# A change to a kernel

A Trainium2 kernel in raw Bass. Each change is traced through the code before it is run; then its result is given, and at the end why.

## The inputs

From the reference program:

~~~python
D_MODEL = 1024
BATCH = 1
SEQ = 256
DEPTH = 2
DIFF_HEADS = 4
DIFF_HEAD_DIM = 64
DIFF_V_DIM = 2 * DIFF_HEAD_DIM
DIFF_WIDTH = DIFF_HEADS * DIFF_V_DIM
WIN_HEADS = 8
WIN_KV_HEADS = 2
WIN_GROUP = WIN_HEADS // WIN_KV_HEADS
WIN_HEAD_DIM = 64
WIN_WIDTH = WIN_HEADS * WIN_HEAD_DIM
WINDOW = 128
BLOCK = 128
REL_BUCKETS = 32
REL_MAX_DIST = 128
TOTAL_HEADS = DIFF_HEADS + WIN_HEADS
C_DQ = DIFF_HEADS * 2 * DIFF_HEAD_DIM
C_DK = DIFF_HEADS * 2 * DIFF_HEAD_DIM
C_DV = DIFF_WIDTH
C_WQ = WIN_WIDTH
C_WK = WIN_KV_HEADS * WIN_HEAD_DIM
C_WV = WIN_KV_HEADS * WIN_HEAD_DIM
C_GATE = 2 * D_MODEL
IN_COLS = C_DQ + C_DK + C_DV + C_WQ + C_WK + C_WV + C_GATE
IN_SPLITS = (C_DQ, C_DQ + C_DK, C_DQ + C_DK + C_DV, C_DQ + C_DK + C_DV + C_WQ,
             C_DQ + C_DK + C_DV + C_WQ + C_WK, C_DQ + C_DK + C_DV + C_WQ + C_WK + C_WV)
N_GROUPS = 4
EXPERTS_PER_GROUP = 8
N_EXPERTS = N_GROUPS * EXPERTS_PER_GROUP
TOP_K = 2
EXPERT_HIDDEN = 512
MOE_BLOCK = 128
RMS_EPS = 1e-6
def setup_inputs(seed: int = 0) -> dict:
    key = jax.random.key(seed)
    ks = jax.random.split(key, 20)
    def nrm(k, shape, s):
        return jax.random.normal(k, shape, jnp.float32) * s
    L, D, F, E = DEPTH, D_MODEL, EXPERT_HIDDEN, N_EXPERTS
    return {
        'x': nrm(ks[0], (BATCH, SEQ, D), 1.0),
        'w_in': nrm(ks[1], (L, D, IN_COLS), D ** -0.5),
        'diff_lambda': nrm(ks[2], (L, 4, DIFF_HEAD_DIM), 0.1),
        'diff_subln': 1.0 + nrm(ks[3], (L, DIFF_V_DIM), 0.02),
        'win_sink': nrm(ks[4], (L, WIN_HEADS), 0.5),
        'w_branch_diff': nrm(ks[5], (L, DIFF_WIDTH, D), DIFF_WIDTH ** -0.5),
        'w_branch_win': nrm(ks[6], (L, WIN_WIDTH, D), WIN_WIDTH ** -0.5),
        'w_out': nrm(ks[7], (L, D, D), D ** -0.5),
        'rel_bias': nrm(ks[8], (REL_BUCKETS, TOTAL_HEADS), 0.5),
        'norm_mix': 1.0 + nrm(ks[9], (L, D), 0.02),
        'norm_ffn': 1.0 + nrm(ks[10], (L, D), 0.02),
        'w_router_group': nrm(ks[11], (L, D, N_GROUPS), D ** -0.5),
        'b_router_group': nrm(ks[12], (L, N_GROUPS), 0.01),
        'w_router_expert': nrm(ks[13], (L, D, E), D ** -0.5),
        'b_router_expert': nrm(ks[14], (L, E), 0.01),
        'w_exp_gate': nrm(ks[15], (L, E, D, F), D ** -0.5),
        'w_exp_up': nrm(ks[16], (L, E, D, F), D ** -0.5),
        'w_exp_down': nrm(ks[17], (L, E, F, D), F ** -0.5),
        'norm_final': 1.0 + nrm(ks[18], (D,), 0.02),
    }
def setup_inputs(seed=0):
    import zlib
    import numpy as np
    out = dict(_drawn_inputs(seed))
    spreads = {}
    factors = {'win_sink': 8.0, 'b_router_group': 2.926, 'norm_final': 8.506, 'b_router_expert': 3.342}
    for name, (base, spread) in spreads.items():
        noise = np.random.default_rng([zlib.crc32(name.encode()), seed]).standard_normal(out[name].shape)
        drawn = base * np.exp(spread * noise) if base else spread * noise
        out[name] = __import__('jax').numpy.asarray(drawn.astype(out[name].dtype))
    for name, factor in factors.items():
        out[name] = (out[name] * factor).astype(out[name].dtype)
    return out
~~~

## The kernel

This version passes the check below. Parts that the changes do not touch are left out, as marked.

~~~python
import math
from contextlib import ExitStack
import concourse.bass as bass
import numpy as np
from concourse import mybir
F32 = mybir.dt.float32
I32 = mybir.dt.int32
U32 = mybir.dt.uint32
ALU = mybir.AluOpType
ACT = mybir.ActivationFunctionType
AX = mybir.AxisListType
P = 128
DEPTH, S, D = 2, 256, 1024
TT = S // P
KD = D // P
DH, WH, KVH, HD = 4, 8, 2, 64
DW = DH * 2 * HD
WINDOW, BUCKETS = 128, 32
HEADS = DH + WH
GROUPS, PER_GROUP = 4, 8
E = GROUPS * PER_GROUP
F = 512
KF = F // P
SCALE = HD ** -0.5
EPS = 1e-6
NEG = -1e30
C_DQ, C_DK, C_DV, C_WQ = 0, DW, 2 * DW, 3 * DW
C_WKV = 4 * DW
C_GATE = C_WKV + 2 * KVH * HD
IN_COLS = C_GATE + 2 * D
REL = 2 * S - 1
SPAN = 3 * P
RING = 6
UNITS_MIX = 12
QUAD = 4
QUADS = E // QUAD
TURNS_MIX = UNITS_MIX // RING
TURNS_QUAD = 3 * QUAD // RING
TURNS_FIRST = 1
LATE_TURNS = 2
TURNS_LAYER = TURNS_MIX + TURNS_FIRST + TURNS_QUAD * (QUADS - 1)
UNIT = KD * 512
SLOTS = 32
ROUNDS = S // SLOTS
ITEMS = DH + WH // 2
GATE_TILES = 2 * KD
RG = 8
RW = RG + E
X_LOADED = 3
QKV_OUT = 17
EARLY = 15
QKV_ACT = (QKV_OUT + 1) // 2
QKV_DVE = QKV_OUT // 2
ADDS_MIX = 2 * TT
ADDS_LAYER = ADDS_MIX + QUADS * 2 * TT
DVE_STEPS_MIX = 53
T_ID, T_TRI, T_ONES, T_IOTA = 0, P, 2 * P, 3 * P
T_GROUP = T_IOTA + S
T_LI = T_GROUP + E
T_OMLI = T_LI + DEPTH
T_W = T_OMLI + DEPTH
def lambda_init(layer):
    return 0.8 - 0.6 * math.exp(-0.3 * layer)
def shape_tables():
    t = np.zeros((P, T_W), np.float32)
    i = np.arange(P)
    t[i, T_ID + i] = 1.0
    t[:, T_TRI:T_TRI + P] = i[:, None] < i[None, :]
    t[:, T_ONES:T_ONES + P] = 1.0
    t[:, T_IOTA:T_IOTA + S] = 1 + np.arange(S)
    t[:, T_GROUP:T_GROUP + E] = 1 + np.arange(E) // PER_GROUP
    for layer in range(DEPTH):
        t[:, T_LI + layer] = lambda_init(layer)
        t[:, T_OMLI + layer] = 1.0 - lambda_init(layer)
    hot = np.zeros((BUCKETS + 1, REL), np.float32)
    half, exact = BUCKETS // 2, BUCKETS // 4
# ... lines 77 to 90 left out
def build(nc, A, out):
    ds = bass.ds
    with ExitStack() as ctx:
        def sb(name, shape, dt=F32):
            return ctx.enter_context(nc.sbuf_tensor(name, shape, dt))
        def pb(name, shape):
            return ctx.enter_context(nc.psum_tensor(name, shape, F32))
        def sem(name):
            return ctx.enter_context(nc.semaphore(name))
        ring = sb("ring", [P, RING, 8, 512])
        late = sb("late", [P, 2 * UNIT + HEADS * SPAN])
        tab = sb("tab", [P, T_W])
        gain_mix = sb("gain_mix", [P, D])
        gain_ffn = sb("gain_ffn", [P, D])
        sub_g = sb("sub_g", [P, DEPTH])
        sinks = sb("sinks", [P, DEPTH, WH])
        lam2 = sb("lam2", [P, DEPTH, 2])
        neg_lam = sb("neg_lam", [P, DEPTH])
        w_r = sb("w_r", [P, DEPTH, KD, RW])
        b_r = sb("b_r", [P, DEPTH, RW])
        relx = sb("relx", [BUCKETS + 1, HEADS])
        eps_c = sb("eps_c", [P, 1])
        warm = sb("warm", [P, 1])
        x = sb("x", [P, TT, D])
        h = sb("h", [P, TT, D])
        hT = sb("hT", [P, KD, S])
        ss = sb("ss", [P, TT])
        rs = sb("rs", [P, TT])
        kdup = sb("kdup", [P, KVH, S])
        wv = sb("wv", [P, TT, KVH * HD])
# ... lines 121 to 124 left out
        sinkexp = sb("sinkexp", [P, 2, 4])
        rec = sb("rec", [P, 2, 4])
        lg = sb("lg", [P, TT, RW])
        masked = sb("masked", [P, TT, E])
# ... lines 129 to 140 left out
        def view(name, tensor, start, shape, rows=P):
            pattern = "p " + " ".join("abcd"[:len(tensor.shape) - 1]) + " -> p (" + " ".join("abcd"[:len(tensor.shape) - 1]) + ")"
            flat = tensor[...].rearrange(pattern) if len(tensor.shape) > 2 else tensor[...]
            flat = flat[0:rows, start:start + math.prod(shape)]
            if len(shape) == 1:
                return flat
            names = "abcd"[:len(shape)]
            return flat.rearrange("p (" + " ".join(names) + ") -> p " + " ".join(names),
                                  **dict(zip(names, shape)))
# ... lines 150 to 163 left out
        junk = (view("junk_mix", hT, 0, (D,)), view("junk_ffn", gates, g2, (D,)))
        lamp = view("lamp", late, UNIT // 2 + DH * S, (DEPTH, 4, HD))
        xg = view("xg", gates, 0, (KD, P))
        ys = view("ys", gates, D, (D,))
# ... lines 168 to 177 left out
        o_wsel = view("o_wsel", gates, g2 + 1728, (TT, SLOTS))
        ident = tab[:, T_ID:T_ID + P]
        tri = tab[:, T_TRI:T_TRI + P]
        ones = tab[:, T_ONES:T_ONES + P]
        iota = tab[:, T_IOTA:T_IOTA + S]
        hot = gates[:, 0, :, :].rearrange("p a b -> p (a b)")[0:BUCKETS + 1, 0:REL]
        f_sb = gates[:, 0, :, :].rearrange("p a b -> p (a b)")[0:HEADS, 1024:1024 + REL]
# ... lines 185 to 188 left out
        scratch = nc.dram_tensor("bias_scratch", (HEADS, 2 * S), F32)
        bias_src_in = sem("bias_src_in")
        tab_in = sem("tab_in")
        const_in = sem("const_in")
        x_in = [sem(f"x_in{t}") for t in range(TT)]
        slot_in = [sem(f"slot_in{i}") for i in range(RING)]
        late_in = [sem(f"late_in_{n}") for n in ("gate", "up", "down")]
        gu_free = sem("gu_free")
        down_free = sem("down_free")
        norm_step = sem("norm_step")
        wkv_in = sem("wkv_in")
        gain_mix_in = sem("gain_mix_in")
        gain_ffn_in = sem("gain_ffn_in")
        gain_free = sem("gain_free")
        bias_row = sem("bias_row")
        bias_row_sb = sem("bias_row_sb")
        bias_out = sem("bias_out")
        bias_in = sem("bias_in")
        lam_sums = sem("lam_sums")
        lam_exp = sem("lam_exp")
        pre_step = sem("pre_step")
        eps_ready = sem("eps_ready")
        x_added = sem("x_added")
        squared = sem("squared")
        root_ready = sem("root_ready")
        h_ready = sem("h_ready")
        hT_psum = sem("hT_psum")
        hT_act = sem("hT_act")
        hT_dve = sem("hT_dve")
        proj_done = sem("proj_done")
        proj_act = sem("proj_act")
        proj_dve = sem("proj_dve")
        gates_ready = sem("gates_ready")
# ... lines 222 to 273 left out
        def fl(a, pair):
            return a[:, 2 * pair:2 * pair + 2, :].rearrange("p a b -> p (a b)")
        def kn(s):
            return ring[:, s, :, :]
        def kw(s):
            return ring[:, s, :, :].rearrange("p k n -> p (k n)").rearrange("p (k n) -> p k n", k=KF)
        BIAS_SRC, CONSTS = 3, 4
        block = ctx.enter_context(nc.Block())
        @block.sync
        def _(sp):
            for t in range(TT):
                sp.dma_start(x[:, t, :], A["x"].rearrange("b (t p) d -> p (b t) d", p=P)[:, t, :]).then_inc(x_in[t], 16)
            MIX_PROJ = QKV_OUT + GATE_TILES
            proj_last = [4, 8, 13, QKV_OUT] + [QKV_OUT + 4 * (i + 1) for i in range(4)]
            with sp.Fori(0, DEPTH) as l:
                def expert(index, where, i):
                    name = ("w_exp_gate", "w_exp_up", "w_exp_down")[i]
                    s = 3 * where + i
                    if where == 2:
                        dst, arrives = (late_down if i == 2 else late_gu[:, i, :, :]), late_in[i]
                    else:
                        dst, arrives = (kw(s) if i == 2 else kn(s)), slot_in[s]
                    order = "o (k p) n -> p (o k) n" if i == 2 else "o (p k) n -> p (o k) n"
                    return sp.dma_start(dst, A[name].rearrange("l e a b -> (l e) a b")[
                        ds(index, 1), :, :].rearrange(order, p=P)).then_inc(arrives, 16)
                sp.wait_ge(gain_free, l * 2 + 1)
                sp.dma_start(gain_mix[:, :], A["norm_mix"][ds(l, 1), :].broadcast_to((P, D))).then_inc(gain_mix_in, 16)
                sp.wait_ge(tab_in, 16)
                sp.wait_ge(bias_src_in, 16 * BIAS_SRC)
                cols = [C_DQ, C_DK, C_DV, C_WQ] + [C_GATE + 512 * i for i in range(4)]
                for u, c in enumerate(cols):
                    if u < RING:
                        sp.wait_ge(down_free if u % 3 == 2 else gu_free, l * E + (u // 3 + 1))
                        sp.sem_inc(sp_marks, 1)
                    else:
                        sp.wait_ge(proj_done, l * MIX_PROJ + proj_last[u - RING])
                    sp.dma_start(kn(u % RING), A["w_in"][ds(l, 1), :, c:c + 512].rearrange(
                        "o (k p) n -> p (o k) n", p=P)).then_inc(slot_in[u % RING], 16)
                    if u == 1:
                        sp.dma_start(wkv[:, :, :], A["w_in"][ds(l, 1), :, C_WKV:C_GATE].rearrange(
                            "o (k p) n -> p (o k) n", p=P)).then_inc(wkv_in, 16)
                    if u == 3:
                        sp.dma_start(gain_ffn[:, :], A["norm_ffn"][ds(l, 1), :].broadcast_to((P, D))).then_inc(gain_ffn_in, 16)
                for u, name in ((8, "w_branch_diff"), (9, "w_branch_win")):
                    sp.wait_ge(proj_done, l * MIX_PROJ + proj_last[u - RING])
                    sp.dma_start(kw(u % RING), A[name][ds(l, 1), :, :].rearrange(
                        "o (k p) n -> p (o k) n", p=P)).then_inc(slot_in[u % RING], 16)
                for u, c in ((10, 0), (11, 512)):
                    sp.wait_ge(proj_done, l * MIX_PROJ + proj_last[u - RING])
                    sp.dma_start(kn(u % RING), A["w_out"][ds(l, 1), :, c:c + 512].rearrange(
                        "o (k p) n -> p (o k) n", p=P)).then_inc(slot_in[u % RING], 16)
                sp.wait_ge(proj_done, l * MIX_PROJ + proj_last[6])
# ... lines 326 to 349 left out
                with sp.Fori(0, E // 2 - 3) as pair:
                    for odd in range(2):
# ... lines 352 to 358 left out
                        expert(index, odd, 2)
            sp.wait_ge(gain_free, DEPTH * 2 + 1)
            sp.dma_start(gain_mix[:, :], A["norm_final"].unsqueeze(0).broadcast_to((P, D))).then_inc(gain_mix_in, 16)
            out_v = out.rearrange("b (t p) d -> p (b t) d", p=P)
            for t in range(TT):
                sp.wait_ge(h_ready, DEPTH * (2 * TT) + t + 1)
                sp.dma_start(out_v[:, t, :], h[:, t, :]).then_inc(y_out, 16)
            sp.wait_ge(y_out, TT * 16)
        @block.gpsimd
        def _(pool):
            pool.memset(eps_c[:, :], EPS).then_inc(eps_ready, 1)
            pool.memset(w_r[:, :, :, GROUPS:RG], 0.0).then_inc(router_pad, 1)
            pool.memset(b_r[:, :, GROUPS:RG], NEG).then_inc(router_pad, 1)
            pool.dma_start(lamp[:, :, :, :],
                           A["diff_lambda"].unsqueeze(0).broadcast_to((P, DEPTH, 4, HD))).then_inc(const_in, 16)
            pool.dma_start(sub_g[:, :], A["diff_subln"].rearrange("l p -> p l"), allow_slow_non_contiguous=True).then_inc(const_in, 16)
            pool.dma_start(sinks[:, :, :], A["win_sink"].unsqueeze(0).broadcast_to((P, DEPTH, WH))).then_inc(const_in, 16)
            pool.dma_start(b_r[:, :, RG:RW],
                           A["b_router_expert"].unsqueeze(0).broadcast_to((P, DEPTH, E))).then_inc(const_in, 16)
            pool.wait_ge(bias_row_sb, 1)
            pool.dma_start(scratch.ap()[:, 0:REL], f_sb).then_inc(bias_out, 16)
            pool.wait_ge(bias_out, 16)
            spread = bass.AP(scratch, 0, [[1, P], [2 * S, HEADS], [1, SPAN]])
            pool.dma_start(bias_t[:, :, :], spread).then_inc(bias_in, 16)
            for l in range(DEPTH):
                pool.dma_start(w_r[:, l, :, 0:GROUPS],
                               A["w_router_group"][l].rearrange("(p k) n -> p k n", p=P)).then_inc(router_in, 16)
                pool.dma_start(w_r[:, l, :, RG:RW],
                               A["w_router_expert"][l].rearrange("(p k) n -> p k n", p=P)).then_inc(router_in, 16)
            pool.dma_start(b_r[:, :, 0:GROUPS],
                           A["b_router_group"].unsqueeze(0).broadcast_to((P, DEPTH, GROUPS))).then_inc(router_in, 16)
            for l in range(1, DEPTH):
                pool.wait_ge(proj_done, l * (QKV_OUT + GATE_TILES) + 1)
                pool.dma_start(bias_t[:, :, :], spread).then_inc(bias_in, 16)
        @block.tensor
        def _(pe):
            pe.wait_ge(bias_src_in, 16 * BIAS_SRC)
            pe.matmul(psA[0:HEADS, 0, 0:REL], relx[:, :], hot, start=True, stop=True).then_inc(bias_row, 1)
            pe.wait_ge(tab_in, 16)
            def transposes(l, norm, t):
                pe.wait_ge(h_ready, l * (2 * TT) + (norm * TT + t + 1))
                dst = psT if t == 0 else psO
                for b in range(2):
                    for k in range(4):
                        i = pe.transpose(dst[:, b, k * P:(k + 1) * P], h[:, t, (4 * b + k) * P:(4 * b + k + 1) * P], ident)
                    i.then_inc(hT_psum, 1)
            def hT_copied(l, norm, t):
                pe.wait_ge(hT_act, l * (2 * TT) + (norm * TT + t + 1))
                pe.wait_ge(hT_dve, l * (2 * TT) + (norm * TT + t + 1))
            def proj_bank_free(l, n):
                m = n - 2
                if m < 0:
                    return
                if m < QKV_OUT and m % 2:
                    pe.wait_ge(proj_dve, l * QKV_DVE + (m // 2 + 1))
                else:
                    done = m // 2 + 1 if m < QKV_OUT else QKV_ACT + m - QKV_OUT + 1
                    pe.wait_ge(proj_act, l * (QKV_ACT + GATE_TILES) + done)
            def slot_loaded(l, u):
                pe.wait_ge(slot_in[u % RING], l * (16 * TURNS_LAYER) + 16 * (u // RING + 1))
            def feature_tile(l, n, w):
                proj_bank_free(l, n)
                for k in range(KD):
                    i = pe.matmul(psA[:, n % 2, 0:S], w[:, k, :], hT[:, k, :], start=(k == 0), stop=(k == KD - 1))
                return i.then_inc(proj_done, 1)
            def token_tile(l, n, t, w, width):
                proj_bank_free(l, n)
                for k in range(KD):
                    i = pe.matmul(psA[:, n % 2, 0:width], hT[:, k, t * P:(t + 1) * P], w[:, k, :],
                                  start=(k == 0), stop=(k == KD - 1))
                return i.then_inc(proj_done, 1)
# ... lines 430 to 442 left out
            def turn_weights(l, i):
                pe.wait_ge(a_ready, l * ITEMS + (i + 1))
                if i:
                    pe.wait_ge(aT_ready, l * ITEMS + i)
                comps = 1 if i < DH else 2
                for c in range(comps):
                    for kt in range(TT):
                        for qt in range(TT):
                            m = pe.transpose(psT[:, c, kt * S + qt * P:kt * S + (qt + 1) * P],
                                             p_s[:, i % 2, c, qt, kt * P:(kt + 1) * P], ident)
                m.then_inc(aT_psum, 1)
# ... lines 454 to 467 left out
            def sum_squares(l, pair):
                pe.wait_ge(o_squared, l * DH + 2 * pair + 2)
                if pair:
                    pe.wait_ge(oss_read, l + 1)
                pe.matmul(psO[:, 1, :], ones, fl(osq, pair), start=True, stop=True).then_inc(oss_done, 1)
            def expert_up(x_cols, gu):
                for k in range(KD):
                    for g in range(4):
                        m = pe.matmul(psT[SLOTS * g:SLOTS * (g + 1), 0, 0:2 * P], x_cols(k),
                                      gu[:, :, k, g * P:(g + 1) * P], start=(k == 0), stop=(k == KD - 1))
                return m
            def expert_down(dn):
                for j in range(KF):
                    for g in range(4):
                        m = pe.matmul(psT[SLOTS * g:SLOTS * (g + 1), 1, 0:S], hidT[:, SLOTS * j:SLOTS * (j + 1)],
                                      dn[:, j, g * S:(g + 1) * S], start=(j == 0), stop=(j == KF - 1))
                return m
            over = pe.alloc_register("over_rounds_pe")
            pe.reg_mov(over, 0)
            with pe.Fori(0, DEPTH) as l:
# ... lines 488 to 546 left out
                def wout(t, half):
                    slot_loaded(l, 10 + half)
                    if t:
                        pe.wait_ge(x_added, l * ADDS_LAYER + (X_LOADED + half + 1))
                    for k in range(KD):
                        m = pe.matmul(psS[:, half, :], mT[:, k, t * P:(t + 1) * P], kn((10 + half) % RING)[:, k, :],
                                      start=(k == 0), stop=(k == KD - 1))
                    m.then_inc(wout_done, 1)
                def router(t, ks):
                    hT_copied(l, 1, t)
                    for k in ks:
                        m = pe.matmul(psA[:, t, 0:RW], hT[:, k, t * P:(t + 1) * P],
                                      w_r[:, ds(l, 1), k, :].rearrange("p o n -> p (o n)"), start=(k == 0), stop=(k == KD - 1))
                    if k == KD - 1:
                        m.then_inc(logits_done, 1)
                pe.wait_ge(m_ready, l * KD + KD)
                pe.wait_ge(router_in, 16 * (2 * DEPTH + 1))
                pe.wait_ge(router_pad, 2)
                wout(0, 0)
# ... lines 566 to 676 left out
        def _(act):
            def square_row(l, norm, t, added):
                act.wait_ge(x_added, added + 2 * t)
                act.activation(junk[norm], x[:, t, :], ACT.Square, accum_out=ss[:, t:t + 1]).then_inc(squared, 1)
                act.wait_ge(squared, l * (2 * TT) + (norm * TT + t + 1))
                act.activation(rs[:, t:t + 1], ss[:, t:t + 1], ACT.Sqrt, bias=eps_c[:, :], scale=1.0 / D).then_inc(root_ready, 1)
            def copy_hT(l, norm, t):
                act.wait_ge(hT_psum, l * 8 + (norm * 4 + 2 * t + 1))
                src = psT if t == 0 else psO
                act.activation(hT[:, 0:4, t * P:(t + 1) * P], src[:, 0, :].rearrange("p (k s) -> p k s", k=4),
                               ACT.Copy).then_inc(hT_act, 1)
            def exps(l, i):
                act.wait_ge(max_ready, l * ITEMS + (i + 1))
                b = i % 2
                for c in range(2):
                    for t in range(TT):
                        n = 2 * c + t
                        m = act.activation(p_s[:, b, c, t, :], p_s[:, b, c, t, :], ACT.Exp, bias=nmx[:, b, n:n + 1],
                                           accum_out=sums[:, b, n:n + 1])
                if i >= DH:
                    hd = 2 * (i - DH)
                    for c in range(2):
                        m = act.activation(sinkexp[:, b, 2 * c:2 * c + 2], nmx[:, b, 2 * c:2 * c + 2], ACT.Exp,
                                           bias=sinks[:, ds(l, 1), hd + c])
                m.then_inc(p_ready, 1)
            act.dma_start(tab[:, :], A["tables"]).then_inc(tab_in, 16)
            act.dma_start(hot, A["hot"]).then_inc(bias_src_in, 16)
            act.dma_start(relx[0:BUCKETS, :], A["rel_bias"]).then_inc(bias_src_in, 16)
            act.dma_start(relx[BUCKETS:BUCKETS + 1, :], A["window_row"]).then_inc(bias_src_in, 16)
            act.wait_ge(eps_ready, 1)
            act.activation(warm[:, :], eps_c[:, :], ACT.Sqrt)
            for t in range(TT):
                act.wait_ge(x_in[t], 16)
                act.sem_inc(x_added, 1 + t * (X_LOADED - 2))
                square_row(0, 0, t, X_LOADED - 2)
            act.wait_ge(lam_sums, 1)
            act.activation(lam2[:, :, :], lam2[:, :, :], ACT.Exp).then_inc(lam_exp, 1)
            over = act.alloc_register("over_rounds_act")
            act.reg_mov(over, 0)
            with act.Fori(0, DEPTH) as l:
                for t in range(TT):
                    copy_hT(l, 0, t)
                outs = ([qkT[:, i, :] for i in range(8)] + [None] + [wv[:, t, :] for t in range(TT)]
                        + [dv[:, t, :] for t in range(TT)] + [qkT[:, 8 + i, :] for i in range(4)])
                for n in range(0, QKV_OUT, 2):
                    if n == EARLY + 1:
                        exps(l, 0)
                    act.wait_ge(proj_done, l * (QKV_OUT + GATE_TILES) + (n + 1))
                    if outs[n] is None:
                        for kv in range(KVH):
                            for half in range(2):
                                m = act.activation(kdup[HD * half:HD * half + HD, kv, :], psA[HD * kv:HD * kv + HD, 0, 0:S], ACT.Copy)
                    else:
                        w = outs[n].shape[-1]
                        m = act.activation(outs[n], psA[:, 0, 0:w], ACT.Copy)
                    m.then_inc(proj_act, 1)
                for i in range(ITEMS):
                    if i:
                        exps(l, i)
                    if i == DH + 1:
                        act.wait_ge(oss_done, l * 2 + 2)
                        act.activation(fl(osq, 0), fl(osq, 0), ACT.Sqrt, bias=eps_c[:, :], scale=1.0 / (2 * HD))
                        act.activation(fl(osq, 1), psO[:, 1, :], ACT.Sqrt, bias=eps_c[:, :],
                                       scale=1.0 / (2 * HD)).then_inc(oss_root, 1)
                    for c in range(2):
# ... lines 742 to 745 left out
                        if c == 0:
                            comps = 1 if i < DH else 2
                            act.wait_ge(aT_psum, l * ITEMS + (i + 1))
                            act.activation(aT[:, 0:comps, :, :].rearrange("p c t s -> p c (t s)"), psT[:, 0:comps, :],
                                           ACT.Copy).then_inc(aT_ready, 1)
                    if i < DH:
                        act.wait_ge(o_ready, l * ITEMS + (i + 1))
                        act.activation(osq[:, i, :], odT[:, i, :], ACT.Square).then_inc(o_squared, 1)
                    if i == 2:
                        act.wait_ge(oss_done, l * 2 + 1)
                        act.activation(fl(osq, 0), psO[:, 1, :], ACT.Copy).then_inc(oss_read, 1)
                for t in range(TT):
                    square_row(l, 1, t, l * ADDS_LAYER + (X_LOADED + 2))
# ... lines 759 to 761 left out
                for t in range(TT):
                    m = act.activation(h[:, t, :], h[:, t, :], ACT.Copy, scale=rs[:, t:t + 1])
                m.then_inc(h_scaled, 1)
                for t in range(TT):
                    act.wait_ge(logits_sb, l * (2 * TT) + (t + 1))
                    act.activation(g_top[:, t, :], lg[:, t, 0:RG], ACT.Exp, bias=small[:, 0, t:t + 1],
                                   accum_out=small[:, 1, t:t + 1]).then_inc(router_exp, 1)
                act.wait_ge(logits_sb, l * (2 * TT) + 2 * TT)
                act.activation(small[:, 2, :], small[:, 2, :], ACT.Exp).then_inc(router_exp, 1)
                act.wait_ge(count_ready, l + 1)
                act.sem_inc(act_marks, 1)
                with act.Fori(0, QUADS) as q:
                    lq = act.snap(l * QUADS + q)
                    act.wait_ge(xg_psum, lq * 2 + 1)
                    act.activation(xg[:, 0:4, :], psS[:, 0, :].rearrange("p (k s) -> p k s", k=4), ACT.Copy).then_inc(xg_act, 1)
                    act.wait_ge(xg_psum, lq * 2 + 2)
                    act.activation(wT[:, :], psO[:, 1, 0:S], ACT.Copy).then_inc(wT_ready, 1)
                    for j in range(QUAD):
                        act.wait_ge(gu_done, lq * QUAD + (j + 1))
                        act.activation(sg[:, :], psT[:, 0, 0:P], ACT.Silu).then_inc(sg_ready, 1)
                        act.wait_ge(hidT_psum, lq * QUAD + (j + 1))
                        act.activation(hidT[:, :], psO[:, 0, 0:P], ACT.Copy).then_inc(hidT_ready, 1)
                        act.wait_ge(down_done, lq * QUAD + (j + 1))
                        for g in range(2):
# ... lines 786 to 789 left out
                        with act.If(count > SLOTS):
                            with act.Fori(1, ROUNDS) as r:
                                with act.If(count > r * SLOTS):
                                    o = act.snap(over)
                                    act.wait_ge(over_pe, o * 8 + 1)
                                    act.activation(o_xg[:, :, :].rearrange("p k s -> p (k s)"), psS[:, 0, 0:KD * SLOTS], ACT.Copy)
                                    act.activation(o_wT[:, :], psO[0:SLOTS, 1, 0:S], ACT.Copy).then_inc(over_act, 1)
                                    act.wait_ge(over_pe, o * 8 + 2)
                                    act.activation(sg[:, :], psT[:, 0, 0:P], ACT.Silu).then_inc(over_act, 1)
                                    act.wait_ge(over_pe, o * 8 + 3)
                                    act.activation(hidT[:, :], psO[:, 0, 0:P], ACT.Copy).then_inc(over_act, 1)
                                    act.wait_ge(over_pe, o * 8 + 4)
                                    for g in range(4):
                                        m = act.activation(o_ys[:, g * S:(g + 1) * S], psT[SLOTS * g:SLOTS * (g + 1), 1, 0:S], ACT.Copy)
                                    m.then_inc(over_act, 1)
                                    act.reg_add(over, over, 1)
# ... lines 806 to 809 left out
                        with act.Else():
                            act.nop()
                act.activation(warm[:, :], eps_c[:, :], ACT.Sqrt)
                nl = act.snap(l + 1)
                for t in range(TT):
                    square_row(nl, 0, t, nl * ADDS_LAYER + (X_LOADED - 2))
        @block.vector
        def _(dve):
            class Steps:
                def __init__(self, semaphore, base):
                    self.semaphore, self.base, self.n = semaphore, base, 0
                def then(self, ins):
                    self.n += 1
                    ins.then_inc(self.semaphore, 1)
                    dve.wait_ge(self.semaphore, self.base + self.n)
                def then_alone(self, ins):
                    self.then(ins)
                    dve.sem_inc(dve_marks, 1)
            def norm_rows(l):
                dve.wait_ge(gain_mix_in, l * 16 + 16)
                st = Steps(norm_step, l * TT)
                for t in range(TT):
                    dve.wait_ge(root_ready, l * (2 * TT) + (t + 1))
                    st.then(dve.reciprocal(rs[:, t:t + 1], rs[:, t:t + 1]))
                    dve.scalar_tensor_tensor(h[:, t, :], x[:, t, :], rs[:, t:t + 1], gain_mix[:, :], ALU.mult,
                                             ALU.mult).then_inc(h_ready, 1)
            dve.sem_inc(gain_free, 1)
            dve.sem_inc(gu_free, 2)
            dve.sem_inc(down_free, 2)
            pre = Steps(pre_step, 0)
            norm_rows(0)
            dve.wait_ge(bias_row, 1)
            dve.tensor_copy(f_sb, psA[0:HEADS, 0, 0:REL]).then_inc(bias_row_sb, 1)
            dve.wait_ge(tab_in, 16)
            dve.wait_ge(const_in, 16 * CONSTS)
            for l in range(DEPTH):
                for i in range(2):
                    pre.then(dve.tensor_tensor(lamp[:, l, 2 * i, :], lamp[:, l, 2 * i, :], lamp[:, l, 2 * i + 1, :], ALU.mult))
                    m = dve.tensor_reduce(lam2[:, l, i:i + 1], lamp[:, l, 2 * i, :], AX.X, ALU.add)
            m.then_inc(lam_sums, 1)
            dve.wait_ge(lam_exp, 1)
            pre.then(dve.tensor_tensor(neg_lam[:, :], lam2[:, :, 1], lam2[:, :, 0], ALU.subtract))
            pre.then(dve.tensor_tensor(neg_lam[:, :], neg_lam[:, :], tab[:, T_LI:T_LI + DEPTH], ALU.subtract))
            pre.then(dve.tensor_tensor(sub_g[:, :], sub_g[:, :], tab[:, T_OMLI:T_OMLI + DEPTH], ALU.mult))
            def copy_hT(l, norm, t):
                dve.wait_ge(hT_psum, l * 8 + (norm * 4 + 2 * t + 2))
                src = psT if t == 0 else psO
                dve.tensor_copy(hT[:, 4:8, t * P:(t + 1) * P],
                                src[:, 1, :].rearrange("p (k s) -> p k s", k=4)).then_inc(hT_dve, 1)
            def backwards(head, heads, t):
                last = SPAN - 1 - (1 - t) * P
                step = SPAN if heads > 1 else 0
                return bass.AP(late, 2 * UNIT + head * SPAN + last, [[2 * UNIT + HEADS * SPAN, P], [step, 2], [-1, S]])
            def logits_out(l, i, st):
                b = i % 2
                dve.wait_ge(scores_done, l * ITEMS + (i + 1))
                for t in range(TT):
                    bias = backwards(i, 1, t) if i < DH else backwards(DH + 2 * (i - DH), 2, t)
                    m = dve.scalar_tensor_tensor(p_s[:, b, :, t, :], psS[:, :, t * S:(t + 1) * S], SCALE, bias,
                                                 ALU.mult, ALU.add)
                m.then_inc(scores_read, 1)
                dve.wait_ge(scores_read, l * ITEMS + (i + 1))
                st.then(dve.tensor_reduce(mx[:, b, :], p_s[:, b, :, :, :].rearrange("p c t s -> p (c t) s"), AX.X, ALU.max))
                if i >= DH:
                    hd = 2 * (i - DH)
                    st.then(dve.tensor_tensor(mx[:, b, :].rearrange("p (c t) -> p c t", c=2),
                                              mx[:, b, :].rearrange("p (c t) -> p c t", c=2),
                                              sinks[:, ds(l, 1), hd:hd + 2].rearrange("p o c -> p (o c)").unsqueeze(2)
                                              .broadcast_to((P, 2, TT)), ALU.max))
                dve.tensor_scalar(nmx[:, b, :], mx[:, b, :], -1.0, None, ALU.mult).then_inc(max_ready, 1)
            def weights(l, i, st):
                b = i % 2
                dve.wait_ge(p_ready, l * ITEMS + (i + 1))
                if i >= DH:
                    st.then(dve.tensor_tensor(sums[:, b, :], sums[:, b, :], sinkexp[:, b, :], ALU.add))
                st.then(dve.reciprocal(rec[:, b, :], sums[:, b, :]))
                if i < DH:
                    st.then(dve.tensor_scalar(rec[:, b, 2:4], rec[:, b, 2:4], neg_lam[:, ds(l, 1)], None, ALU.mult))
                    for t in range(TT):
                        m = dve.tensor_scalar(p_s[:, b, 1, t, :], p_s[:, b, 1, t, :], rec[:, b, 2 + t:3 + t], None, ALU.mult)
                    st.then(m)
                    for t in range(TT):
                        m = dve.scalar_tensor_tensor(p_s[:, b, 0, t, :], p_s[:, b, 0, t, :], rec[:, b, t:t + 1],
                                                     p_s[:, b, 1, t, :], ALU.mult, ALU.add)
                else:
                    v = p_s[:, b, :, :, :].rearrange("p c t s -> p (c t) s")
                    m = dve.tensor_tensor(v, v, rec[:, b, :].unsqueeze(2).broadcast_to((P, 4, S)), ALU.mult)
                m.then_inc(a_ready, 1)
            over = dve.alloc_register("over_rounds_dve")
            dve.reg_mov(over, 0)
            with dve.Fori(0, DEPTH) as l:
                st = Steps(dve_step, dve.snap(l * DVE_STEPS_MIX))
                for t in range(TT):
                    copy_hT(l, 0, t)
                outs = ([qkT[:, i, :] for i in range(8)] + [None] + [wv[:, t, :] for t in range(TT)]
                        + [dv[:, t, :] for t in range(TT)] + [qkT[:, 8 + i, :] for i in range(4)])
                for n in range(1, QKV_OUT, 2):
                    if n == EARLY:
                        dve.wait_ge(bias_in, l * 16 + 16)
                        logits_out(l, 0, st)
                    dve.wait_ge(proj_done, l * (QKV_OUT + GATE_TILES) + (n + 1))
                    w = outs[n].shape[-1]
                    dve.tensor_copy(outs[n], psA[:, 1, 0:w]).then_inc(proj_dve, 1)
                for i in range(ITEMS):
                    weights(l, i, st)
                    if i + 1 < ITEMS:
                        logits_out(l, i + 1, st)
                    if i > DH:
                        dve.wait_ge(oss_root, l + 1)
                        for head in {DH + 1: (0,), DH + 2: (1,), DH + 3: (2, 3)}[i]:
                            st.then(dve.reciprocal(osq[:, head, :], osq[:, head, :]))
                            m = dve.scalar_tensor_tensor(odT[:, head, :], odT[:, head, :], sub_g[:, ds(l, 1)], osq[:, head, :],
                                                         ALU.mult, ALU.mult)
                        if i == ITEMS - 1:
                            m.then_inc(od_ready, 1)
                    dve.wait_ge(av_done, l * ITEMS + (i + 1))
# ... lines 926 to 928 left out
                for c in range(KD):
                    dve.wait_ge(branch_done, l * KD + (c + 1))
                    dve.scalar_tensor_tensor(mtmp[:, c % 2, :, :], gates[:, :, c, :], 1.0,
                                             psA[:, c % 2, :].rearrange("p (b s) -> p b s", b=2),
                                             ALU.add, ALU.mult).then_inc(branch_read, 1)
                    dve.wait_ge(branch_read, l * KD + (c + 1))
                    dve.tensor_tensor(mT[:, c, :], mtmp[:, c % 2, 0, :], mtmp[:, c % 2, 1, :], ALU.add).then_inc(m_ready, 1)
                dve.wait_ge(gain_ffn_in, l * 16 + 16)
                def by_feature(a, order, half):
                    return a.rearrange("q " + order + " -> q p k", k=KD)[:, half * (P // 2):(half + 1) * (P // 2), :]
                for t in range(TT):
                    for half in range(2):
                        n = 2 * t + half + 1
                        dve.wait_ge(wout_done, l * 2 * TT + n)
                        c = slice(half * 512, half * 512 + 512)
                        dve.scalar_tensor_tensor(x[:, t, c], psS[:, half, :], 0.5, x[:, t, c], ALU.mult, ALU.add).then_inc(x_added, 1)
                        dve.wait_ge(x_added, l * ADDS_LAYER + (X_LOADED + n))
                        m = dve.tensor_tensor(by_feature(h[:, t, :], "(k p)", half), by_feature(x[:, t, :], "(p k)", half),
                                              by_feature(gain_ffn[:, :], "(p k)", half), ALU.mult)
                    m.then_inc(h_ready, 1)
                    if t == 0:
# ... lines 950 to 957 left out
                for t in range(TT):
                    dve.wait_ge(logits_done, l * TT + (t + 1))
                    m = dve.scalar_tensor_tensor(lg[:, t, :], psA[:, t, 0:RW], rs[:, t:t + 1],
                                                 b_r[:, ds(l, 1), :].rearrange("p o n -> p (o n)"), ALU.mult, ALU.add)
                st.then_alone(m)
                for t in range(TT):
# ... lines 964 to 984 left out
                st.then(m)
                dve.tensor_tensor(small[:, 2, :], e_top[:, :, 1], e_top[:, :, 0], ALU.subtract).then_inc(logits_sb, 2)
                st.then(dve.tensor_scalar(e_place[:, :, :], e_at[:, :, 0:2], 1.0, None, ALU.add))
                for t in range(TT):
                    for c in range(2):
                        m = dve.tensor_scalar(hot_e[:, t, c, :], iota[:, 0:E], e_place[:, t, c:c + 1], None, ALU.is_equal)
                st.then(m)
                dve.tensor_tensor(mask[:, :, :], hot_e[:, :, 0, :], hot_e[:, :, 1, :], ALU.add).then_inc(mask_ready, 1)
                dve.wait_ge(router_exp, l * (TT + 1) + (TT + 1))
                st.then(dve.tensor_scalar(small[:, 3, :], small[:, 2, :], 1.0, None, ALU.add))
# ... lines 995 to 1012 left out
                with dve.Fori(0, QUADS) as q:
# ... lines 1014 to 1026 left out
                    for j in range(QUAD):
                        dve.wait_ge(sg_ready, lq * QUAD + (j + 1))
                        dve.tensor_tensor(hid[:, :], sg[:, :], psT[:, 0, P:2 * P], ALU.mult).then_inc(hid_ready, 1)
                        dve.wait_ge(down_done, lq * QUAD + (j + 1))
                        for g in (2, 3):
# ... lines 1032 to 1035 left out
                        with dve.If(count > SLOTS):
                            with dve.Fori(1, ROUNDS) as r:
                                with dve.If(count > r * SLOTS):
# ... lines 1039 to 1047 left out
                                    dve.wait_ge(over_act, o * 4 + 2)
                                    dve.tensor_tensor(hid[:, :], sg[:, :], psT[:, 0, P:2 * P], ALU.mult).then_inc(over_dve, 1)
                                    for t in range(TT):
                                        for half in range(2):
                                            dve.wait_ge(over_pe, o * 8 + (5 + 2 * t + half))
                                            c = slice(half * 512, half * 512 + 512)
                                            dve.tensor_tensor(x[:, t, c], x[:, t, c], psA[:, half, :], ALU.add).then_inc(over_dve, 1)
                                    dve.wait_ge(over_dve, o * 6 + 6)
                                    dve.reg_add(over, over, 1)
# ... lines 1057 to 1062 left out
                    for t in range(TT):
                        for half in range(2):
                            dve.wait_ge(comb_done, lq * (2 * TT) + (2 * t + half + 1))
                            c = slice(half * 512, half * 512 + 512)
                            dve.tensor_tensor(x[:, t, c], x[:, t, c], psA[:, half, :], ALU.add).then_inc(x_added, 1)
                    dve.wait_ge(x_added, l * ADDS_LAYER + q * (2 * TT) + (ADDS_MIX + 2 * TT + X_LOADED))
                    dve.sem_inc(dve_marks, 1)
                norm_rows(dve.snap(l + 1))
_INS = ["x", "w_in", "diff_lambda", "diff_subln", "win_sink", "w_branch_diff", "w_branch_win", "w_out", "rel_bias",
        "norm_mix", "norm_ffn", "w_router_group", "b_router_group", "w_router_expert", "b_router_expert",
        "w_exp_gate", "w_exp_up", "w_exp_down", "norm_final"]
def kernel(**inputs):
# ... lines 1075 to 1078 left out
    tables, hot, window_row = shape_tables()
    for name, a in [(n, inputs[n]) for n in _INS] + [("tables", tables), ("hot", hot), ("window_row", window_row)]:
        a = np.ascontiguousarray(a)
        arrays[f"in_{name}_dram"] = a
        aps[name] = nc.dram_tensor(f"in_{name}_dram", a.shape, mybir.dt.from_np(a.dtype), kind="ExternalInput").ap()
    out = nc.dram_tensor("out_0_dram", (1, S, D), F32, kind="ExternalOutput").ap()
# ... lines 1085 to 1088 left out
~~~

## The check

Each version is built for the chip and then run in the instruction-level simulator with its race detector on. The run must end, and the outputs must be finite and agree with the reference within bounds. A version can fail by a data race, a semaphore race, a deadlock, NaN or inf, wrong values, a read of memory that it has not written, or a refusal by the build. The simulator fills memory that was never written with NaN and refuses most reads of bytes that still belong to an earlier tile.

## Change 1, to the kernel above

~~~diff
--- before.py
+++ after.py
@@ -53,7 +53,7 @@
 QKV_DVE = QKV_OUT // 2
 ADDS_MIX = 2 * TT
 ADDS_LAYER = ADDS_MIX + QUADS * 2 * TT
-DVE_STEPS_MIX = 53
+DVE_STEPS_MIX = 55
 T_ID, T_TRI, T_ONES, T_IOTA = 0, P, 2 * P, 3 * P
 T_GROUP = T_IOTA + S
 T_LI = T_GROUP + E
@@ -105,7 +105,8 @@
         sub_g = sb("sub_g", [P, DEPTH])
         sinks = sb("sinks", [P, DEPTH, WH])
         lam2 = sb("lam2", [P, DEPTH, 2])
-        neg_lam = sb("neg_lam", [P, DEPTH])
+        lam_e = sb("lam_e", [P, 2])
+        neg_lam = sb("neg_lam", [P, 1])
         w_r = sb("w_r", [P, DEPTH, KD, RW])
         b_r = sb("b_r", [P, DEPTH, RW])
         relx = sb("relx", [BUCKETS + 1, HEADS])
@@ -206,6 +207,7 @@
         bias_in = sem("bias_in")
         lam_sums = sem("lam_sums")
         lam_exp = sem("lam_exp")
+        sub_ready = sem("sub_ready")
         pre_step = sem("pre_step")
         eps_ready = sem("eps_ready")
         x_added = sem("x_added")
@@ -283,6 +285,8 @@
         def _(sp):
             for t in range(TT):
                 sp.dma_start(x[:, t, :], A["x"].rearrange("b (t p) d -> p (b t) d", p=P)[:, t, :]).then_inc(x_in[t], 16)
+                if t == 0:
+                    sp.dma_start(tab[:, :], A["tables"]).then_inc(tab_in, 16)
             MIX_PROJ = QKV_OUT + GATE_TILES
             proj_last = [4, 8, 13, QKV_OUT] + [QKV_OUT + 4 * (i + 1) for i in range(4)]
             with sp.Fori(0, DEPTH) as l:
@@ -298,8 +302,7 @@
                         ds(index, 1), :, :].rearrange(order, p=P)).then_inc(arrives, 16)
                 sp.wait_ge(gain_free, l * 2 + 1)
                 sp.dma_start(gain_mix[:, :], A["norm_mix"][ds(l, 1), :].broadcast_to((P, D))).then_inc(gain_mix_in, 16)
-                sp.wait_ge(tab_in, 16)
-                sp.wait_ge(bias_src_in, 16 * BIAS_SRC)
+                sp.wait_ge(x_in[TT - 1], 16)
                 cols = [C_DQ, C_DK, C_DV, C_WQ] + [C_GATE + 512 * i for i in range(4)]
                 for u, c in enumerate(cols):
                     if u < RING:
@@ -378,6 +381,13 @@
             pool.wait_ge(bias_row_sb, 1)
             pool.dma_start(scratch.ap()[:, 0:REL], f_sb).then_inc(bias_out, 16)
             pool.wait_ge(bias_out, 16)
+            pool.wait_ge(const_in, 16 * CONSTS)
+            pool.wait_ge(tab_in, 16)
+            for l in range(DEPTH):
+                for i in range(2):
+                    pool.tensor_tensor(lamp[:, l, 2 * i, :], lamp[:, l, 2 * i, :], lamp[:, l, 2 * i + 1, :],
+                                       ALU.mult).then_inc(pre_step, 1)
+            pool.tensor_tensor(sub_g[:, :], sub_g[:, :], tab[:, T_OMLI:T_OMLI + DEPTH], ALU.mult).then_inc(sub_ready, 1)
             spread = bass.AP(scratch, 0, [[1, P], [2 * S, HEADS], [1, SPAN]])
             pool.dma_start(bias_t[:, :, :], spread).then_inc(bias_in, 16)
             for l in range(DEPTH):
@@ -699,18 +709,15 @@
                         m = act.activation(sinkexp[:, b, 2 * c:2 * c + 2], nmx[:, b, 2 * c:2 * c + 2], ACT.Exp,
                                            bias=sinks[:, ds(l, 1), hd + c])
                 m.then_inc(p_ready, 1)
-            act.dma_start(tab[:, :], A["tables"]).then_inc(tab_in, 16)
+            act.wait_ge(eps_ready, 1)
+            act.activation(warm[:, :], eps_c[:, :], ACT.Sqrt)
             act.dma_start(hot, A["hot"]).then_inc(bias_src_in, 16)
             act.dma_start(relx[0:BUCKETS, :], A["rel_bias"]).then_inc(bias_src_in, 16)
             act.dma_start(relx[BUCKETS:BUCKETS + 1, :], A["window_row"]).then_inc(bias_src_in, 16)
-            act.wait_ge(eps_ready, 1)
-            act.activation(warm[:, :], eps_c[:, :], ACT.Sqrt)
             for t in range(TT):
                 act.wait_ge(x_in[t], 16)
                 act.sem_inc(x_added, 1 + t * (X_LOADED - 2))
                 square_row(0, 0, t, X_LOADED - 2)
-            act.wait_ge(lam_sums, 1)
-            act.activation(lam2[:, :, :], lam2[:, :, :], ACT.Exp).then_inc(lam_exp, 1)
             over = act.alloc_register("over_rounds_act")
             act.reg_mov(over, 0)
             with act.Fori(0, DEPTH) as l:
@@ -720,6 +727,9 @@
                         + [dv[:, t, :] for t in range(TT)] + [qkT[:, 8 + i, :] for i in range(4)])
                 for n in range(0, QKV_OUT, 2):
                     if n == EARLY + 1:
+                        act.wait_ge(lam_sums, DEPTH * 2)
+                        act.activation(lam_e[:, :], lam2[:, ds(l, 1), :].rearrange("p o c -> p (o c)"),
+                                       ACT.Exp).then_inc(lam_exp, 1)
                         exps(l, 0)
                     act.wait_ge(proj_done, l * (QKV_OUT + GATE_TILES) + (n + 1))
                     if outs[n] is None:
@@ -836,21 +846,9 @@
             dve.sem_inc(gain_free, 1)
             dve.sem_inc(gu_free, 2)
             dve.sem_inc(down_free, 2)
-            pre = Steps(pre_step, 0)
             norm_rows(0)
             dve.wait_ge(bias_row, 1)
             dve.tensor_copy(f_sb, psA[0:HEADS, 0, 0:REL]).then_inc(bias_row_sb, 1)
-            dve.wait_ge(tab_in, 16)
-            dve.wait_ge(const_in, 16 * CONSTS)
-            for l in range(DEPTH):
-                for i in range(2):
-                    pre.then(dve.tensor_tensor(lamp[:, l, 2 * i, :], lamp[:, l, 2 * i, :], lamp[:, l, 2 * i + 1, :], ALU.mult))
-                    m = dve.tensor_reduce(lam2[:, l, i:i + 1], lamp[:, l, 2 * i, :], AX.X, ALU.add)
-            m.then_inc(lam_sums, 1)
-            dve.wait_ge(lam_exp, 1)
-            pre.then(dve.tensor_tensor(neg_lam[:, :], lam2[:, :, 1], lam2[:, :, 0], ALU.subtract))
-            pre.then(dve.tensor_tensor(neg_lam[:, :], neg_lam[:, :], tab[:, T_LI:T_LI + DEPTH], ALU.subtract))
-            pre.then(dve.tensor_tensor(sub_g[:, :], sub_g[:, :], tab[:, T_OMLI:T_OMLI + DEPTH], ALU.mult))
             def copy_hT(l, norm, t):
                 dve.wait_ge(hT_psum, l * 8 + (norm * 4 + 2 * t + 2))
                 src = psT if t == 0 else psO
@@ -884,7 +882,7 @@
                     st.then(dve.tensor_tensor(sums[:, b, :], sums[:, b, :], sinkexp[:, b, :], ALU.add))
                 st.then(dve.reciprocal(rec[:, b, :], sums[:, b, :]))
                 if i < DH:
-                    st.then(dve.tensor_scalar(rec[:, b, 2:4], rec[:, b, 2:4], neg_lam[:, ds(l, 1)], None, ALU.mult))
+                    st.then(dve.tensor_scalar(rec[:, b, 2:4], rec[:, b, 2:4], neg_lam[:, :], None, ALU.mult))
                     for t in range(TT):
                         m = dve.tensor_scalar(p_s[:, b, 1, t, :], p_s[:, b, 1, t, :], rec[:, b, 2 + t:3 + t], None, ALU.mult)
                     st.then(m)
@@ -910,6 +908,10 @@
                     dve.wait_ge(proj_done, l * (QKV_OUT + GATE_TILES) + (n + 1))
                     w = outs[n].shape[-1]
                     dve.tensor_copy(outs[n], psA[:, 1, 0:w]).then_inc(proj_dve, 1)
+                dve.wait_ge(lam_exp, l + 1)
+                dve.wait_ge(sub_ready, 1)
+                st.then(dve.tensor_tensor(neg_lam[:, :], lam_e[:, 1:2], lam_e[:, 0:1], ALU.subtract))
+                st.then(dve.tensor_tensor(neg_lam[:, :], neg_lam[:, :], tab[:, ds(T_LI + l, 1)], ALU.subtract))
                 for i in range(ITEMS):
                     weights(l, i, st)
                     if i + 1 < ITEMS:
~~~

### Trace

1. The hunks, in order.
- `DVE_STEPS_MIX` goes from 53 to 55, the per-layer base of `dve_step`.
- `lam_e` [P, 2] is new, and `neg_lam` shrinks from [P, DEPTH] to [P, 1].
- A semaphore `sub_ready` is new.
- SP loads `tab` after x tile 0. The ACT load of `tab` is gone.
- SP's waits on `tab_in` and `bias_src_in` before the weight loads become `x_in[TT - 1]` >= 16.
- Pool gains waits on `const_in` and `tab_in`, four in-place products in `lamp` that increment `pre_step`, and the `sub_g` product that increments `sub_ready`.
- ACT moves its warm-up forward and loses the exp on `lam2` after `lam_sums` >= 1.
- ACT gains, at n == EARLY + 1, a wait on `lam_sums` >= DEPTH * 2 and an exp from `lam2` into `lam_e`, which increments `lam_exp`.
- DVE loses the preamble: products, reductions, `lam_sums`, `neg_lam`, `sub_g`.
- `weights` reads `neg_lam[:, :]`.
- DVE gains waits on `lam_exp` and `sub_ready` and two `st.then` subtracts before the item loop.

2. Step count. The two added `st.then` calls run once per layer, and nothing counted by `st` leaves the loop, since the removed `pre` calls used `pre_step`. 53 + 2 = 55, so layer 1's base of 55 matches.

3. Table load. Does every reader of `tab` still have an order? PE keeps `pe.wait_ge(tab_in, 16)` before its transposes. Pool waits on `tab_in` before reading `T_OMLI`. DVE's first read shown is `tab[:, ds(T_LI + l, 1)]`, after `dve.wait_ge(sub_ready, 1)`; Pool's increment rides on an instruction behind the `tab_in` wait. That chain holds, with 16 reached by one DMA.

4. SP's replaced waits. The weight loads go to `ring` and `wkv`, while `hot` lives in `gates` and `relx` is its own tensor. PE still has `pe.wait_ge(bias_src_in, 16 * BIAS_SRC)`. The removed waits look like pacing only. The declaration of `wkv` is among the lines left out, so an alias with `lamp` cannot be decided here.

5. Pool products. SBUF fp32 operands are legal for Pool. `pool.wait_ge(const_in, 16 * CONSTS)` asks for 64, and four DMAs (`lamp`, `sub_g`, `sinks`, `b_r`) give 4 * 16 = 64. The four products touch disjoint slices: l = 0 writes index 0 and reads 1, then writes 2 and reads 3; l = 1 does the same in its own rows. None reads another's output. `sub_g` is separate as well, so the lack of a barrier between Q7 cores, which the Trainium skill warns of in "GPSIMD Engine Reference", does no harm here.

6. Could the later Pool access to `lamp` collide with another view of `late`? `lamp` starts at 2048 + 1024 = 3072 floats and spans 512. The views that may share those bytes are in the lines left out. No collision is shown, though the risk remains because DVE no longer finishes with `lamp` before its projection copies.

7. Who consumes `pre_step`? Previously `Steps(pre_step, 0)` waited on it. Now Pool raises it to 4 and no printed line waits on it. The products need a consumer that reduces them, so the chain continues at `lam_sums`.

8. The `lam_sums` chain. Before the change there was one printed producer, `m.then_inc(lam_sums, 1)` on the last `tensor_reduce`, and one wait, `act.wait_ge(lam_sums, 1)`. The DVE hunk deletes all four executions of `dve.tensor_reduce(lam2[:, l, i:i + 1], ...)` and the increment with them. The new wait is `act.wait_ge(lam_sums, DEPTH * 2)`, which asks for 4. No added line contains `then_inc(lam_sums` or `accum_out=lam2`. Could an unprinted line supply it? Lines outside the hunks are the same as in the old version, where the value needed was 1 and the DVE block provided it. The hunk offsets also add up (+3 at the Pool hunk, +10 at the first ACT hunk, -2 at the last), which speaks against a missing hunk. The semaphore has no shown increment and stays at 0.

9. Which engine reaches that wait, and when? In layer 0, ACT runs n = 0, 2, ..., 14, making 8 `proj_act` increments. At n = 16, EARLY + 1 = 16, so it meets the wait before `exps(l, 0)`. It needs 4 and sees 0. It issues neither the exp into `lam_e` nor `lam_exp`.

10. Does anything else free it? DVE takes n = 1 to 15; at n = 15 it runs `logits_out(l, 0, st)` and its last copy, then stops at `dve.wait_ge(lam_exp, l + 1)`, which needs 1 and has 0. Even without that stop, `weights` needs `p_ready`, raised only by `exps`. PE computes tile 16 and then depends on `proj_act` for the bank of tile 18: m = 16, done = 9, while ACT has given 8. SP waits on `proj_done` for later ring slots. Pool finishes layer 0's preamble and then waits for `proj_done` >= 34, since QKV_OUT + GATE_TILES is 17 + 16 = 33. None of these raises `lam_sums`, so the stop is permanent.

11. Does an earlier fault come first? `lam2` now has no writer, but its read sits behind the blocked wait and is never issued. The copy of `f_sb` reads psA bank 0 before projection tile 0 writes it. DVE's `hT_dve` increments come from later instructions in the same FIFO, and PE's `hT_copied` helper waits on them; the part of PE's loop that calls it is left out. No new access to that bank was added. In layer 1 the single-column `neg_lam` is rewritten after layer 0's uses on DVE, but layer 1 is never reached.

12. ACT's moved warm-up still follows `act.wait_ge(eps_ready, 1)`. Its `hot` and `relx` DMAs are issued afterwards and depend on no one else, so `bias_row` and `bias_out` still arrive. `bias_in` reaches 16 too, since Pool's two new waits are both met. DVE thus does get through n = 15, as step 10 assumed.

13. Weighing. The certain fault on every schedule is the missing producer of `lam_sums`: ACT is expected to wait for ever at n = 16 of layer 0, with DVE behind it on `lam_exp`. A race on `lamp` with an unprinted alias is only possible and rests on lines not visible. The forecast is a hang.

Verdict before the run: it deadlocks (chance of passing: 2 in 100).

### Result

The version deadlocked.

~~~text
DeadlockException: Deadlock detected!
simulate(): machine quiescent with 5 timeline(s) still parked — deadlock:
  The program has branches, so an instruction said to be still to come may never run.
  Core 0: ACT is stuck at I-4602 (FusedRegOps, just before kernel.py:731): lam_sums (Sem125) is 0 and must be >= 4. Nothing found on this core adds to it.
  Core 0: DVE is stuck at I-3582 (EventSemaphore, just before kernel.py:913): lam_exp (Sem126) is 0 and must be >= 1. ACT I-2935 (Activation, kernel.py:731) would add 1, but comes 2 instructions after I-4602, where ACT is stuck.
  Core 0: PE is stuck at I-573 (RegisterAlu, just before kernel.py:432): proj_act (Sem138) is 8 and must be >= 9. ACT I-2896 (Activation, kernel.py:741) adds 1 on each pass of its loop, and ACT is stuck in that loop at I-4602; 24 more instructions would add to it.
  Core 0: PL is stuck at I-327 (DMACopy, kernel.py:402): proj_done (Sem137) is 17 and must be >= 34. PE I-377 (Matmult, kernel.py:432) adds 1 on each pass of its loop, and PE is stuck in that loop at I-573; 32 more instructions would add to it.
  Core 0: SP is stuck at I-4531 (FusedRegOps, just before kernel.py:326): proj_done (Sem137) is 17 and must be >= 21. PE I-377 (Matmult, kernel.py:432) adds 1 on each pass of its loop, and PE is stuck in that loop at I-573; 32 more instructions would add to it.
~~~

## Trying a fix

Step 8 found this fault: ACT is stuck because `lam_sums` is 0 and must be >= 4, with no producer left. The repair can write all four sums in `lam2` after Pool's products and add 1 for each. DVE also finishes with `lamp` before its projection copies.

~~~diff
--- before.py
+++ after.py
@@ -850,4 +850,9 @@
             dve.wait_ge(bias_row, 1)
             dve.tensor_copy(f_sb, psA[0:HEADS, 0, 0:REL]).then_inc(bias_row_sb, 1)
+            dve.wait_ge(pre_step, DEPTH * 2)
+            for l in range(DEPTH):
+                for i in range(2):
+                    dve.tensor_reduce(lam2[:, l, i:i + 1], lamp[:, l, 2 * i, :], AX.X, ALU.add).then_inc(lam_sums, 1)
+            dve.wait_ge(lam_sums, DEPTH * 2)
             def copy_hT(l, norm, t):
                 dve.wait_ge(hT_psum, l * 8 + (norm * 4 + 2 * t + 2))
~~~

Pool raises `pre_step` to 4 after DVE's `bias_row_sb`, so the new wait closes no cycle. Four reductions then bring `lam_sums` to 4 and write all of `lam2`. The second wait finishes the reads of `lamp` before `copy_hT`, so projection outputs in `late` come later. `dve_step` gains nothing, and 55 stands. The remaining risk is a second fault the deadlock hid, likely an ordering lost with the removed waits. Chance of passing: 87 in 100.

The patched version passed the check.

The pass confirms that four reductions on DVE, each adding 1 to `lam_sums`, cure the stop; the patched version was not run on a chip. It adds more order than the code shows to be needed: DVE stands before `copy_hT` until Pool's products, themselves behind `bias_out`, are done. Pool's products could go ahead of `pool.wait_ge(bias_row_sb, 1)`. Neither new wait was tested alone.

## Why change 1 failed

The rule comes from the code and the message: a wait for at least a count needs increments that add up to at least that count, none of which lies behind the wait. Before the change, DVE's preamble wrote `lam2`, raised `lam_sums` once and then waited for `lam_exp`, which matched ACT's single wait. Change 1 deleted the reductions and that increment, put none in their place, and raised ACT's wait to 4.

A chip would be harmed too: the Trainium skill, in "Debugging Trainium Hangs", names an unsatisfiable semaphore wait as a usual cause of a hang. The chip was not run.

The trace in hindsight. The forecast was right, and step 8 decided it. Steps 9 and 10 follow the stop to the other engines.

Step 10 is false in "depends on `proj_act` for the bank of tile 18". `proj_done` is 17, so tiles 0 to 16 are done and tile 17 is not. By `proj_bank_free`, the bank of tile 17 asks for `proj_dve` >= 8, which DVE has met. The wait for 9 on `proj_act` therefore likely stands in left-out lines; the value 9 is right.

The result settles the doubt over an unprinted producer. Steps 4 and 6 left aliases open on left-out lines. The patched version does not test an alias of `lamp` with projection outputs, since it finishes with `lamp` before them. It also writes all of `lam2`, whose missing writer step 11 noted.

To carry over. When a change moves or removes an instruction that writes a result and increments a semaphore, look for the new instruction that does both, and compare the sum of the increments that can come before each wait with the value that the wait asks for.
